# A change to a kernel

A Trainium2 kernel in Tile for eight cores. Each change is traced through the code before it is run; then its result is given, and at the end why.

## The inputs

From the reference program:

~~~python
D_MODEL = 1024
BATCH = 1
SEQ = 2048
DEPTH = 2
CHUNK = 64
D_MIX = D_MODEL
N_GROUPS = 4
GROUP_W = D_MIX // N_GROUPS
HEAD_DIM = 64
N_HEADS_G = GROUP_W // HEAD_DIM
FOX_BLOCK = 128
SWA_WINDOW = 128
SWA_CHUNKS = SWA_WINDOW // CHUNK
SWA_KV_HEADS = 2
KV_W = SWA_KV_HEADS * HEAD_DIM
RWKV_LORA = 64
RWKV_PRE = 3 * GROUP_W + 2 * RWKV_LORA
CONV_WIDTH = 3
ROPE_THETA = 10000.0
EPS = 1e-6
RWKV_LN_EPS = 64e-5
IN_COLS = (GROUP_W, GROUP_W, GROUP_W, N_HEADS_G, GROUP_W,
           RWKV_PRE, GROUP_W,
           GROUP_W, KV_W, KV_W, GROUP_W,
           GROUP_W, GROUP_W, GROUP_W, GROUP_W)
D_IN = 3 * GROUP_W + N_HEADS_G + GROUP_W + RWKV_PRE + GROUP_W + GROUP_W + 2 * KV_W + GROUP_W + 4 * GROUP_W
kernel_name = "hybrid_fox_rwkv7_swa_shortconv_trunk"
_drawn_inputs = setup_float32
def setup_float32(seed: int = 0) -> dict:
    key = jax.random.key(0)
    ks = jax.random.split(key, 24)
    f32 = jnp.float32
    L = DEPTH
    def nrm(k, shape, scale):
        return jax.random.normal(k, shape, f32) * scale
    return {
        "x": nrm(ks[0], (BATCH, SEQ, D_MODEL), 1.0),
        "norm_g": 1.0 + nrm(ks[1], (L, D_MODEL), 0.02),
        "w_in": nrm(ks[2], (L, D_MODEL, D_IN), D_MODEL ** -0.5),
        "fox_b_f": 2.0 + nrm(ks[3], (L, N_HEADS_G), 0.5),
        "fox_q_norm": 1.0 + nrm(ks[4], (L, HEAD_DIM), 0.02),
        "fox_k_norm": 1.0 + nrm(ks[5], (L, HEAD_DIM), 0.02),
        "rwkv_mu": jax.random.uniform(ks[6], (L, RWKV_PRE), f32),
        "rwkv_w0": -3.0 + nrm(ks[7], (L, GROUP_W), 0.5),
        "rwkv_w_up": nrm(ks[8], (L, RWKV_LORA, GROUP_W), 0.1 * RWKV_LORA ** -0.5),
        "rwkv_a0": nrm(ks[9], (L, GROUP_W), 0.1),
        "rwkv_a_up": nrm(ks[10], (L, RWKV_LORA, GROUP_W), 0.5 * RWKV_LORA ** -0.5),
        "rwkv_k_k": 0.85 + nrm(ks[11], (L, GROUP_W), 0.05),
        "rwkv_k_a": 1.0 + nrm(ks[12], (L, GROUP_W), 0.05),
        "rwkv_r_k": nrm(ks[13], (L, N_HEADS_G, HEAD_DIM), 0.1),
        "rwkv_ln_g": 1.0 + nrm(ks[14], (L, GROUP_W), 0.02),
        "rwkv_ln_b": nrm(ks[15], (L, GROUP_W), 0.02),
        "swa_sinks": nrm(ks[16], (L, N_HEADS_G), 0.5),
        "swa_q_norm": 1.0 + nrm(ks[17], (L, HEAD_DIM), 0.02),
        "swa_k_norm": 1.0 + nrm(ks[18], (L, HEAD_DIM), 0.02),
        "conv_w": nrm(ks[19], (L, CONV_WIDTH, GROUP_W), CONV_WIDTH ** -0.5),
        "w_out": nrm(ks[20], (L, D_MIX, D_MODEL), D_MIX ** -0.5),
    }
def setup_float32(seed=0):
    import zlib
    import numpy as np
    out = dict(_drawn_inputs(seed))
    spreads = {}
    factors = {'fox_q_norm': 8.0,
     'fox_k_norm': 8.0,
     'rwkv_w_up': 8.0,
     'rwkv_a0': 3.029,
     'rwkv_k_k': 4.39,
     'rwkv_ln_g': 7.222,
     'rwkv_ln_b': 6.724,
     'swa_sinks': 8.0,
     'swa_q_norm': 8.0,
     'swa_k_norm': 8.0}
    for name, (base, spread) in spreads.items():
        noise = np.random.default_rng([zlib.crc32(name.encode()), seed]).standard_normal(out[name].shape)
        drawn = base * np.exp(spread * noise) if base else spread * noise
        out[name] = __import__('jax').numpy.asarray(drawn.astype(out[name].dtype))
    for name, factor in factors.items():
        out[name] = (out[name] * factor).astype(out[name].dtype)
    return out
def setup_inputs():
    return {k: jnp.asarray(v).astype(jnp.bfloat16) for k, v in setup_float32(0).items()}
~~~

## The kernel

This version passes the check below. Parts that the changes do not touch are left out, as marked.

~~~python
import numpy as np
import ml_dtypes
import concourse.bass as bass
from concourse import mybir
BF = mybir.dt.bfloat16
H16 = mybir.dt.float16
F32 = mybir.dt.float32
AF = mybir.ActivationFunctionType
OP = mybir.AluOpType
AX = mybir.AxisListType
GROUPS = [list(range(8))]
NEG = -1.0e9
CDEC = float(np.exp(-0.5))
L = 2
def input_shard_spec():
    return {}
def _const_tables():
    i = np.arange(128)
    t, s = i[:, None], i[None, :]
    ident = (t == s).astype(np.float32)
# ... lines 21 to 43 left out
    cs = np.concatenate([np.cos(ang), np.sin(ang)], 1).astype(np.float32).reshape(16, 128, 64)
    frow = np.zeros((8, 2, 8, 2, 4, 128), np.float32)
    wpre = np.zeros((8, 128, 2, 8, 2), np.float32)
    smask = np.zeros((8, 128, 2, 192), np.float32)
    for c in range(8):
        for R in range(8):
# ... lines 50 to 68 left out
def kernel(tc, ins, outs):
    nc = tc.nc
    V, S, P, T = nc.vector, nc.scalar, nc.gpsimd, nc.tensor
    out = outs[0]
    table, cols, ctab_np, frow_np, smask_np = _const_tables()
    tab_d = nc.inline_tensor(table, name="ktab")
# ... lines 75 to 77 left out
    pid = nc.partition_id()
    from contextlib import ExitStack
    es = ExitStack()
    with es:
        cp = es.enter_context(tc.tile_pool(name="const", bufs=1))
        wp = es.enter_context(tc.tile_pool(name="wts", bufs=5))
        kp = es.enter_context(tc.tile_pool(name="work", bufs=1))
        pp = es.enter_context(tc.psum_pool(name="ps", bufs=2))
        def ct_(shape, dt, name):
            return cp.tile(shape, dt, name=name)
        def wt_(shape, dt, tag, bufs=1):
            return kp.tile(shape, dt, name=tag, tag=tag, bufs=bufs)
        def r2k(shape, dt):
            return kp.tile(shape, dt, name="r2k", tag="r2k", bufs=7)
        def q2k(shape, dt):
            return kp.tile(shape, dt, name="q2k", tag="q2k", bufs=4)
        def r1k(shape, dt):
            return kp.tile(shape, dt, name="r1k", tag="r1k", bufs=10)
        def ps_(shape, dt, tag):
            return pp.tile(shape, dt, name="ps_" + tag, tag=tag)
        xin = cp.tile([128, 2, 1024], BF, name="xin", tag="xbf")
        xr = ins["x"][0]
# ... lines 100 to 106 stand in the diff
        GCOLS = [
            [(1028, 1540)], [(1540, 1924)], [(512, 1028)], [(0, 512)], [(2180, 2692)],
            [(3204, 3716)], [(2948, 3204), (3716, 3972)], [(1924, 2180), (2692, 2948)],
        ]
        wload = [0]
        def load_g(l, gi):
            t = wp.tile([128, 8, 516], BF, name="wg", tag="wg")
            if gi < 8:
                pieces, src0 = GCOLS[gi], ins["w_in"][l]
            else:
                pieces, src0 = [((gi - 8) * 512, (gi - 7) * 512)], ins["w_out"][l]
            c = 0
            for (a, b) in pieces:
                src = src0[:, a:b].rearrange("(k p) n -> p k n", p=128)
                for q in range(2):
                    nc.sync.dma_start(t[:, 4 * q:4 * q + 4, c:c + b - a], src[:, 4 * q:4 * q + 4, :])
                c += b - a
            return t
        NR = 31
        prow = ct_([L * NR, 128], BF, "prow")
        r0 = 0
        PIDX = {}
        for nm, n in (("norm_g", 8), ("rwkv_mu", 7), ("rwkv_w0", 2), ("rwkv_a0", 2), ("rwkv_k_k", 2), ("rwkv_k_a", 2), ("rwkv_r_k", 2), ("conv_w", 6)):
            h_ = ins[nm]
            src = h_[:, :, :].rearrange("l a b -> (l a b)") if nm in ("rwkv_r_k", "conv_w") else h_[:, :].rearrange("l a -> (l a)")
            nc.sync.dma_start(prow[r0:r0 + L * n, :], src.rearrange("(r p) -> r p", p=128))
# ... lines 133 to 138 stand in the diff
        o = 0
        for nm, n in (("fox_b_f", 4), ("fox_q_norm", 64), ("fox_k_norm", 64), ("swa_q_norm", 64), ("swa_k_norm", 64), ("rwkv_ln_g", 256), ("rwkv_ln_b", 256), ("swa_sinks", 4)):
            nc.gpsimd.dma_start(brow[0:1, o:o + L * n], ins[nm][:, :].rearrange("l a -> (l a)").unsqueeze(0))
            for l in range(L):
                BIDX[nm, l] = (o + l * n, n)
            o += L * n
        ctab = ct_([128, 160], F32, "ctab")
        nc.gpsimd.dma_start(ctab[:], ctab_d[bass.ds(pid, 1), :, :].rearrange("a p n -> p (a n)"))
        cs = ctab[:, 0:128].rearrange("p (h n) -> p h n", h=2)
        wpre = ctab[:, 128:160].rearrange("p (h n) -> p h n", h=2)
        wupz = ct_([128, L, 2, 256], BF, "wupz")
        P.memset(wupz[:], 0.0)
        nc.gpsimd.dma_start(wupz[0:64, :, 0, :], ins["rwkv_w_up"][:, :, :].rearrange("l p n -> p l n"))
        nc.gpsimd.dma_start(wupz[64:128, :, 1, :], ins["rwkv_a_up"][:, :, :].rearrange("l p n -> p l n"))
        smask = ct_([128, 2, 192], BF, "smask")
        nc.gpsimd.dma_start(smask[:].rearrange("p a b -> p (a b)"), smask_d[bass.ds(pid, 1), :, :].rearrange("a p n -> p (a n)"))
# ... lines 155 to 161 stand in the diff
        HV = ct_([64, 10, 2, 128], H16, "HV")
        P.memset(HV[:], 0.0)
        pps = ps_([128, L * NR], BF, "a")
# ... lines 165 to 170 stand in the diff
        V.tensor_scalar(hb[:], prm[:], 0.5, None, op0=OP.mult)
        bc = ct_([128, L * NB], BF, "bc")
        for a in range(0, L * NB, 512):
            b = min(a + 512, L * NB)
            bps = ps_([128, 512], F32, "a")
            T.matmul(bps[:, 0:b - a], C("ones")[0:1, :], brow[0:1, a:b], start=True, stop=True)
            S.copy(bc[:, a:b], bps[:, 0:b - a])
        def B(nm, l):
            o, n = BIDX[nm, l]
            return bc[:, o:o + n]
        def PR(nm, l, i, src=None):
            j = PIDX[nm, l] + i
            return (src if src is not None else prm)[:, j:j + 1]
        smk = ct_([128, 4, 128], BF, "smk")
        P.memset(smk[:], 1.0)
        P.memset(smk[:, :, 0:1], 0.0)
        tri32 = ct_([128, 128], F32, "tri32")
        V.tensor_copy(tri32[:], C("m4")[:, 256:384])
        one32 = ct_([128, 128], F32, "one32")
        P.memset(one32[:], 1.0)
        id16 = ct_([128, 128], H16, "id16")
        V.tensor_copy(id16[:], C("ident"))
        id32 = ct_([128, 128], F32, "id32")
        V.tensor_copy(id32[:], C("ident"))
        QTk = ct_([128, 2, 4, 72], BF, "QTk")
# ... lines 196 to 199 left out
        KTk = ct_([128, 2, 4, 72], BF, "KTk")
        P.memset(KTk[:], 0.0)
        P.memset(KTk[:, :, :, 64:66], 1.0)
        VTk = ct_([128, 2, 4, 65], H16, "VTk")
        P.memset(VTk[:, :, :, 64:65], 1.0)
        ARz = ct_([128, 2, 2, 4, 128], BF, "ARz")
        P.memset(ARz[:], 0.0)
        Sbd = ct_([128, 2, 2, 128], BF, "Sbd")
        P.memset(Sbd[:], 0.0)
        Sall = ct_([128, 16, 2, 64], BF, "Sall")
        P.memset(Sall[:, 0], 0.0)
        I32 = mybir.dt.int32
        def rsqrt(dst, src, n, mul, eps, op0=OP.mult, op1=OP.add):
            x = wt_([128, n], F32, "rsx%d" % n, 2)
            y = wt_([128, n], F32, "rsy%d" % n, 2)
            t = wt_([128, n], F32, "rst%d" % n, 2)
            V.tensor_scalar(x[:], src, mul, eps, op0=op0, op1=op1)
            V.tensor_scalar(y[:].bitcast(I32), x[:].bitcast(I32), -0.5, float(0x5F3759DF), op0=OP.mult, op1=OP.add)
            V.tensor_scalar(x[:], x[:], -0.5, None, op0=OP.mult)
            for it in range(2):
                V.tensor_tensor(t[:], y[:], y[:], op=OP.mult)
                V.tensor_tensor(t[:], t[:], x[:], op=OP.mult)
# ... lines 222 to 228 stand in the diff
            with tc.high_priority(offset=None if l == 0 else 60):
                hT = wt_([128, 8, 2, 128], H16, "hT")
                ss = wt_([128, 2, 2], F32, "ss", 2)
                rs = wt_([128, 2], F32, "rs", 2)
                g0 = PIDX["norm_g", l]
                for h in range(2):
                    hn = q2k([128, 1024], H16)
                    for q in range(2):
# ... lines 237 to 250 stand in the diff
            def proj_tok(ps_ap, wt, c0, n, h):
                for k in range(8):
                    T.matmul(ps_ap, hT[:, k, h, :], wt[:, k, c0:c0 + n], start=(k == 0), stop=(k == 7))
            preE = kp.tile([128, 7, 2, 129], F32, name="preE", tag="plpre", bufs=1)
            pm = kp.tile([128, 7, 2, 128], F32, name="pm", tag="big8", bufs=1)
            for i0 in (0, 2, 4, 6):
                n = min(2, 7 - i0)
                pa = ps_([128, 2, 2, 128], F32, "a")
                for j in range(n):
                    proj_ch(pa[:, j].rearrange("p a b -> p (a b)"), wg[(i0 + j) // 4], (i0 + j) % 4 * 128)
# ... lines 261 to 266 stand in the diff
                pa = ps_([128, 512], F32, "a")
                proj_tok(pa[:, 0:260], wg[2], 0, 260, h)
                V.tensor_tensor(fl[:, h, :], pa[:, 256:260], B("fox_b_f", l), op=OP.add)
                S.copy(VTk[:, h, :, 0:64], pa[:, 0:256].rearrange("p (a b) -> p a b", a=4))
            fab = wt_([128, 2, 4], F32, "fab")
            S.activation(fab[:], fl[:], AF.Abs)
            S.activation(fab[:], fab[:], AF.Exp, scale=-1.0)
            S.activation(fab[:], fab[:], AF.Ln, bias=1.0)
            V.tensor_scalar(fl[:], fl[:], 0.0, None, op0=OP.min)
            V.tensor_tensor(logf[:], fl[:], fab[:], op=OP.subtract)
# ... lines 277 to 425 stand in the diff
                tha = r2k([128, 2, 2, 128], F32)
                for q, (th, nm) in enumerate(((thw, "rwkv_w0"), (tha, "rwkv_a0"))):
# ... lines 428 to 430 left out
                    for j in range(2):
                        S.activation(th[:, j].rearrange("p h t -> p (h t)"), pr[:, j], AF.Tanh, bias=PR(nm, l, j, hb), scale=0.5)
                sw = r2k([128, 4, 128], F32)
                V.tensor_scalar(sw[:], thw[:].rearrange("p j h t -> p (j h) t"), 0.5, 0.5, op0=OP.mult, op1=OP.add)
                Lc = r2k([128, 4, 128], F32)
                fl2 = "p a b -> p (a b)"
                V.tensor_tensor_scan(Lc[:].rearrange(fl2), smk[:].rearrange(fl2), sw[:].rearrange(fl2), 0.0, op0=OP.mult, op1=OP.add)
                eLm = wt_([128, 4], F32, "eLm")
                S.activation(eLm[:], Lc[:, :, 63], AF.Exp, scale=-CDEC)
                Lr = r2k([128, 4, 128], F32)
                V.tensor_tensor(Lr[:], Lc[:], bcast(Lc[:, :, 63], 128), op=OP.subtract)
# ... lines 442 to 494 left out
                for jh in range(4):
                    j, h = jh // 2, jh % 2
                    tp = ps_([128, 8, 128], BF, "r")
# ... lines 498 to 500 left out
                tp = ps_([128, 8, 128], H16, "r")
# ... lines 502 to 523 left out
                X = r2k([128, 8, 128], BF)
# ... lines 525 to 591 left out
                PL = kp.tile([128, 8, 2, 2, 192], BF, name="PL", tag="plpre", bufs=1)
                with tc.collective(replica_groups=GROUPS, shared_outs=[PL[:]], sems=1) as cc:
                    (sm,) = cc.sems
                    inc = cc.remote_dma_broadcast_einops(PL[:].rearrange("p r h j f -> p r (h j f)"), pay[:].rearrange("p h j f -> p (h j f)"), remote_sem=sm, repeat="R p f -> S p R f")
                    cc.wait_inc(sm, inc, acquire=[PL[:]])
# ... lines 597 to 624 left out
                for blk in range(15):
                    R, h = (blk, 0) if blk < 8 else (15 - blk, 1)
# ... lines 627 to 641 left out
                V.tensor_tensor(y[:], pr[:].rearrange("p a (b v) -> p (a b) v", b=2), Yl[:], op=OP.add)
                ysq = r2k([128, 8, 64], F32)
                S.activation(ysq[:], y[:], AF.Square)
                ym = wt_([128, 8], F32, "ym")
                yv = wt_([128, 8], F32, "yv")
                V.tensor_reduce(ym[:], y[:], axis=AX.X, op=OP.add)
                V.tensor_reduce(yv[:], ysq[:], axis=AX.X, op=OP.add)
# ... lines 649 to 651 left out
                V.scalar_tensor_tensor(yv[:], yv[:], 1.0 / 64, ym2[:], op0=OP.mult, op1=OP.subtract)
                yr = wt_([128, 8], F32, "yr")
                rsqrt(yr[:], yv[:], 8, 1.0, 64e-5)
                V.tensor_tensor(y[:], y[:], bcast(ym[:], 64), op=OP.subtract)
                V.tensor_tensor(y[:], y[:], bcast(yr[:], 64), op=OP.mult)
                yrw = wt_([128, 2, 256], H16, "yrw")
                yj = y[:].rearrange("p (j h b) v -> p h j (b v)", j=2, h=2)
                for h in range(2):
                    V.tensor_tensor(yj[:, h], yj[:, h], glg[:, h].rearrange("p (j c) -> p j c", j=2), op=OP.mult)
                    V.tensor_tensor(yrw[:, h].rearrange("p (j c) -> p j c", j=2), yj[:, h], gbj[:, h], op=OP.add)
# ... lines 662 to 683 stand in the diff
                mx = wt_([128, 4], F32, "mxs", 2)
                for kv in range(2):
                    V.tensor_reduce(mx[:, 2 * kv:2 * kv + 2], sm_[kv][:], axis=AX.X, op=OP.max)
                V.tensor_tensor(mx[:], mx[:], B("swa_sinks", l), op=OP.max)
# ... lines 688 to 690 left out
                pb = q2k([128, 4, 192], H16)
                for hd in range(4):
                    S.activation(pb[:, hd], sm_[hd // 2][:, hd % 2], AF.Exp, bias=nm_[:, hd:hd + 1], accum_out=dn[:, hd:hd + 1])
                es_ = wt_([128, 4], F32, "ess", 2)
                V.tensor_tensor(es_[:], nm_[:], B("swa_sinks", l), op=OP.add)
                S.activation(es_[:], es_[:], AF.Exp)
                V.tensor_tensor(dn[:], dn[:], es_[:], op=OP.add)
# ... lines 698 to 710 stand in the diff
                    T.matmul(pa[:, hd], pT[0:64, 4 + hd], svh[:, h, 64 * kv:64 * kv + 64], start=False, stop=True)
# ... lines 712 to 742 stand in the diff
            for h in range(2):
                O = ps_([128, 4, 65], F32, "o")
                for hd in range(4):
                    items = [(KT[0:69, h, hd, :], VTk[:, h, hd, :], True)]
                    items += [(KA[0:71, R, 0, hd, :], VA[:, R, 0, hd, :], False) for R in range(7 + h)]
                    if h:
                        items += [(KA[0:71, R, 1, hd, :], VA[:, R, 1, hd, :], False) for R in range(1, 8)]
                    for i in range(0, len(items), 4):
                        pa = ps_([128, 4, 128], F32, "s")
                        pt = wt_([128, 4, 128], H16, "pt", 3)
                        for e in range(4):
                            kx, vx, diag = items[i + e]
                            if diag:
                                T.matmul(pa[:, e], C("ident"), C("mkq"), start=True, stop=False)
                            nr = 69 if diag else 71
                            T.matmul(pa[:, e], kx, QT[0:nr, h, hd, :], start=not diag, stop=True)
                        S.activation(pt[:], pa[:], AF.Exp)
                        for e in range(4):
                            n = i + e
                            T.matmul(O[:, hd, :], pt[:, e, :], items[n][1], start=(n == 0), stop=(n == len(items) - 1))
# ... lines 763 to 767 left out
                tp = ps_([128, 8, 128], H16, "s")
# ... lines 769 to 773 left out
                        evs = [wp.tile([128, 8, 516], BF, name="wg", tag="wg")[:, :, 0:512] for q in range(2)]
# ... lines 775 to 781 left out
                if last:
                    og = out[0].rearrange("(b p) n -> p b n", p=128)
                    with tc.collective(replica_groups=GROUPS, shared_outs=evs, sems=2) as cc:
                        incs = [cc.remote_dma_broadcast_einops(evs[q], xn[:, h, q * 512:(q + 1) * 512], remote_sem=cc.sems[q], repeat="R p f -> S p R f") for q in range(2)]
                        for q in range(2):
                            cc.wait_inc(cc.sems[q], incs[q], acquire=[evs[q]])
# ... lines 788 to 794 left out
            x_cur = xn
~~~

## The check

Each version is built for the chip and then run in the instruction-level simulator with its race detector on. The run must end, and the outputs must be finite and agree with the reference within bounds. A version can fail by a data race, a semaphore race, a deadlock, NaN or inf, wrong values, a read of memory that it has not written, or a refusal by the build. The simulator fills memory that was never written with NaN and refuses most reads of bytes that still belong to an earlier tile. Tile gives a tile its slot at its first write; tiles of one tag take their slots in the order in which the code first writes them, while other ready work may be reordered; a deadlock over slots is found when the kernel is built.

## Change 1, to the kernel above

~~~diff
--- before.py
+++ after.py
@@ -100,7 +100,6 @@
         nc.sync.dma_start(xin[:, 0, :], xr[bass.ds(pid * 128, 128), :])
         nc.sync.dma_start(xin[:, 1, :], xr[bass.ds((15 - pid) * 128, 128), :])
         tab = ct_([128, table.shape[1]], BF, "tab")
-        nc.sync.dma_start(tab[:], tab_d[:, :])
         def C(name):
             o, n = cols[name]
             return tab[:, o:o + n]
@@ -133,6 +132,7 @@
             for l in range(L):
                 PIDX[nm, l] = r0 + l * n
             r0 += L * n
+        nc.sync.dma_start(tab[:], tab_d[:, :])
         NB = 64 * 4 + 512 + 8
         brow = kp.tile([1, L * NB], BF, name="brow", tag="big8", bufs=1)
         BIDX = {}
@@ -155,7 +155,8 @@
         KA = ct_([72, 8, 2, 4, 128], BF, "KA")
         VA = ct_([128, 8, 2, 4, 65], H16, "VA")
         nc.gpsimd.dma_start(KA[69:71].rearrange("p a b c d -> p (a b c d)"), frow_d[bass.ds(pid, 1), :, :].rearrange("a p n -> p (a n)"))
-        EA = ct_([128, 10, 2, 11], F32, "EA")
+        EA = ct_([128, 10, 2, 7], F32, "EA")
+        EF = ct_([128, 8, 2, 4], F32, "EF")
         P.memset(EA[:], 0.0)
         HK = ct_([128, 10, 2, 68], H16, "HK")
         P.memset(HK[:], 0.0)
@@ -165,6 +166,8 @@
         T.transpose(pps[:], prow[:], C("ident")[0:L * NR, 0:L * NR])
         prm = ct_([128, L * NR], F32, "prm")
         V.tensor_copy(prm[:], pps[:])
+        c2 = ct_([128, L * NR], F32, "c2")
+        V.tensor_scalar(c2[:], prm[:], 2.0, None, op0=OP.mult)
         omu = ct_([128, L * NR], F32, "omu")
         V.tensor_scalar(omu[:], prm[:], -1.0, 1.0, op0=OP.mult, op1=OP.add)
         hb = ct_([128, L * NR], F32, "hb")
@@ -222,7 +225,7 @@
                 V.scalar_tensor_tensor(dst if it == 1 else y[:], t[:], 1.5, y[:], op0=OP.add, op1=OP.mult)
         def bcast(ap, n):
             return ap.unsqueeze(ap.ndim).to_broadcast(list(ap.shape) + [n])
-        PRI = 420
+        PRI = 600
         x_cur = xin
         for l in range(L):
             wg = [load_g(l, gi) for gi in range(10)]
@@ -237,14 +240,21 @@
                         S.activation(hn[:, q * 512:q * 512 + 512], x_cur[:, h, q * 512:q * 512 + 512], AF.Square, scale=1.0 / 32, accum_out=ss[:, h, q:q + 1])
                     rsqrt(rs[:, h:h + 1], ss[:, h, 0:1], 1, ss[:, h, 1:2], 1e-6, op0=OP.add)
                     hn = q2k([128, 1024], H16)
-                    if h == 0:
-                        V.tensor_scalar(hn[:], x_cur[:, h, :], rs[:, h:h + 1], None, op0=OP.mult)
-                    else:
-                        S.activation(hn[:], x_cur[:, h, :], AF.Copy, scale=rs[:, h:h + 1])
+                    V.tensor_scalar(hn[:], x_cur[:, h, :], rs[:, h:h + 1], None, op0=OP.mult)
                     tp = ps_([128, 8, 128], H16, "s")
                     for k in range(8):
                         T.transpose(tp[:, k, :], hn[:, k * 128:(k + 1) * 128], id16[:])
                     V.tensor_tensor(hT[:, :, h, :], tp[:], bcast(prm[:, g0:g0 + 8], 128), op=OP.mult)
+            ropet = {}
+            for nm in ("swa_k_norm", "swa_q_norm"):
+                wv = B(nm, l).rearrange("p (i d) -> p i d", i=2)
+                ctb = wt_([128, 2, 2, 32], F32, "ctb" + nm)
+                stb = wt_([128, 2, 2, 32], F32, "stb" + nm)
+                for h in range(2):
+                    V.tensor_tensor(ctb[:, h], cs[:, h, 0:32].unsqueeze(1).to_broadcast([128, 2, 32]), wv, op=OP.mult)
+                V.scalar_tensor_tensor(stb[:, :, 0], cs[:, :, 32:64], -1.0, wv[:, 1:2].to_broadcast([128, 2, 32]), op0=OP.mult, op1=OP.mult)
+                V.tensor_tensor(stb[:, :, 1], cs[:, :, 32:64], wv[:, 0:1].to_broadcast([128, 2, 32]), op=OP.mult)
+                ropet[nm] = (ctb, stb)
             def proj_ch(ps_ap, wt, c0):
                 for k in range(8):
                     T.matmul(ps_ap, wt[:, k, c0:c0 + 128], hT[:, k].rearrange("p a b -> p (a b)"), start=(k == 0), stop=(k == 7))
@@ -261,6 +271,15 @@
                 S.copy(preE[:, i0:i0 + n, :, 1:129], pa[:, 0:n])
                 for j in range(n):
                     S.activation(pm[:, i0 + j], pa[:, j], AF.Copy, scale=PR("rwkv_mu", l, i0 + j, omu))
+            ea = wt_([128, 2, 7], F32, "ea")
+            V.tensor_copy(ea[:], preE[:, :, :, 128].rearrange("p i h -> p h i"))
+            with tc.collective(replica_groups=GROUPS, shared_outs=[EA[:, 1:9]], sems=1) as cc:
+                (sm,) = cc.sems
+                inc = cc.remote_dma_broadcast_einops(EA[:, 1:9], ea[:], remote_sem=sm, repeat="R p h f -> S p R h f")
+                cc.wait_inc(sm, inc, acquire=[EA[:, 1:9]])
+            P.tensor_copy(EA[:, 9, 1], EA[:, 8, 0])
+            P.tensor_copy(preE[:, :, 0, 0], EA[:, bass.ds(pid, 1), 0, :].rearrange("p a b -> p (a b)"))
+            P.tensor_copy(preE[:, :, 1, 0], EA[:, bass.ds(pid + 2, 1), 1, :].rearrange("p a b -> p (a b)"))
             logf = wt_([128, 2, 4], F32, "logf")
             fl = wt_([128, 2, 4], F32, "fl")
             for h in range(2):
@@ -277,149 +296,146 @@
             fps = ps_([128, 2, 8], F32, "r")
             T.matmul(fps[:, 0, :], tri32[:], logf[:].rearrange("p a b -> p (a b)"), start=True, stop=True)
             T.matmul(fps[:, 1, :], one32[:], logf[:].rearrange("p a b -> p (a b)"), start=True, stop=True)
-            ea = wt_([128, 2, 11], F32, "ea")
-            V.tensor_copy(ea[:, :, 7:11], fps[:, 1, :].rearrange("p (a b) -> p a b", a=2))
-            V.tensor_copy(ea[:, :, 0:7], preE[:, :, :, 128].rearrange("p i h -> p h i"))
+            ef = wt_([128, 2, 4], F32, "ef")
+            V.tensor_copy(ef[:], fps[:, 1, :].rearrange("p (a b) -> p a b", a=2))
             Fc = wt_([128, 2, 4], F32, "Fc")
             V.tensor_copy(Fc[:], fps[:, 0, :].rearrange("p (a b) -> p a b", a=2))
-            with tc.collective(replica_groups=GROUPS, shared_outs=[EA[:, 1:9]], sems=1) as cc:
+            with tc.collective(replica_groups=GROUPS, shared_outs=[EF[:]], sems=1) as cc:
                 (sm,) = cc.sems
-                inc = cc.remote_dma_broadcast_einops(EA[:, 1:9], ea[:], remote_sem=sm, repeat="R p h f -> S p R h f")
-                cc.wait_inc(sm, inc, acquire=[EA[:, 1:9]])
-            P.tensor_copy(EA[:, 9, 1, 0:7], EA[:, 8, 0, 0:7])
-            P.tensor_copy(preE[:, :, 0, 0], EA[:, bass.ds(pid, 1), 0, 0:7].rearrange("p a b -> p (a b)"))
-            P.tensor_copy(preE[:, :, 1, 0], EA[:, bass.ds(pid + 2, 1), 1, 0:7].rearrange("p a b -> p (a b)"))
-            off = wt_([128, 2, 4], F32, "off")
-            offt = wt_([128, 2, 4, 16], F32, "offt")
-            totv = EA[:, 1:9, :, 7:11].rearrange("p r h f -> p f r h")
-            for h in range(2):
-                V.tensor_tensor(offt[:, h].rearrange("p f (r h) -> p f r h", r=8), totv, wpre[:, h].rearrange("p (r h) -> p r h", r=8).unsqueeze(1).to_broadcast([128, 4, 8, 2]), op=OP.mult)
-            V.tensor_reduce(off[:], offt[:], axis=AX.X, op=OP.add)
-            V.tensor_tensor(Fc[:], Fc[:], off[:], op=OP.add)
-            V.tensor_scalar(Fc[:], Fc[:], -1.0, None, op0=OP.mult)
-            V.tensor_copy(KTk[:, :, :, 66], Fc[:])
-            V.tensor_tensor(Fc[:], Fc[:], KTk[:, :, :, 66], op=OP.subtract)
-            V.tensor_copy(KTk[:, :, :, 67], Fc[:])
-            V.tensor_tensor(Fc[:], Fc[:], KTk[:, :, :, 67], op=OP.subtract)
-            V.tensor_copy(KTk[:, :, :, 68], Fc[:])
-            def gate2(dst, wt, c0):
-                pa = ps_([128, 2, 256], F32, "a")
-                for h in range(2):
-                    proj_tok(pa[:, h], wt, c0, 256, h)
-                tg = q2k([128, 2, 256], F32)
-                S.activation(tg[:], pa[:], AF.Tanh, scale=0.5)
-                V.scalar_tensor_tensor(dst[:], tg[:], 1.0, pa[:], op0=OP.add, op1=OP.mult)
+                inc = cc.remote_dma_broadcast_einops(EF[:], ef[:], remote_sem=sm, repeat="R p h f -> S p R h f")
+                cc.wait_inc(sm, inc, acquire=[EF[:]])
             gf = wt_([128, 2, 256], H16, "gf")
             gr = wt_([128, 2, 256], H16, "gr")
             gs = wt_([128, 2, 256], H16, "gs")
+            def gate2(dst, wt, c0):
+                pa = ps_([128, 2, 256], F32, "a")
+                for h in range(2):
+                    proj_tok(pa[:, h], wt, c0, 256, h)
+                tg = q2k([128, 2, 2, 256], H16)
+                S.activation(tg[:, 0], pa[:], AF.Tanh, scale=0.5)
+                S.copy(tg[:, 1], pa[:])
+                P.tensor_tensor(dst[:], tg[:, 0], tg[:, 1], op=OP.mult)
+                P.tensor_tensor(dst[:], dst[:], tg[:, 1], op=OP.add)
             gate2(gf, wg[2], 260)
-            rawF = wt_([128, 2, 8, 64], H16, "rawF")
-            rawS = wt_([128, 2, 8, 64], H16, "rawS")
-            sF = wt_([128, 2, 8], F32, "sF")
-            sS = wt_([128, 2, 6], F32, "sS")
-            for raw, sx, wt, nh in ((rawF, sF, wg[3], 8), (rawS, sS, wg[4], 6)):
-                for h in range(2):
-                    pa = ps_([128, 8, 64], F32, "a")
-                    proj_tok(pa[:].rearrange("p a b -> p (a b)"), wt, 0, 512, h)
-                    S.copy(raw[:, h], pa[:])
-                    sq = q2k([128, 8, 64], F32)
-                    S.activation(sq[:, 0:nh], pa[:, 0:nh], AF.Square)
-                    V.tensor_reduce(sx[:, h], sq[:, 0:nh], axis=AX.X, op=OP.add)
-            rF = wt_([128, 2, 8], F32, "rF")
-            rsqrt(rF[:].rearrange("p a b -> p (a b)"), sF[:].rearrange("p a b -> p (a b)"), 16, 1.0 / 64, 1e-6)
-            V.tensor_scalar(rF[:, :, 0:4], rF[:, :, 0:4], 0.125, None, op0=OP.mult)
-            for h in range(2):
-                qn = q2k([128, 8, 64], F32)
-                V.tensor_tensor(qn[:], rawF[:, h], bcast(rF[:, h], 64), op=OP.mult)
-                V.tensor_tensor(KTk[:, h, :, 0:64], qn[:, 4:8], B("fox_k_norm", l).unsqueeze(1).to_broadcast([128, 4, 64]), op=OP.mult)
-                V.tensor_tensor(QTk[:, h, :, 0:64], qn[:, 0:4], B("fox_q_norm", l).unsqueeze(1).to_broadcast([128, 4, 64]), op=OP.mult)
-            P.memset(QTk[:, :, :, 64:66], 0.0)
-            QT = wt_([72, 2, 4, 128], BF, "QT")
-            KT = wt_([72, 2, 4, 128], BF, "KT")
-            def transp(dst, srct):
-                tp = ps_([128, 8, 128], BF, "s")
-                for h in range(2):
-                    for hd in range(4):
-                        T.transpose(tp[0:72, h * 4 + hd, :], srct[:, h, hd, :], C("ident"))
-                V.tensor_copy(dst[:].rearrange("p a b c -> p (a b) c"), tp[0:72])
-            transp(KT, KTk)
-            transp(QT, QTk)
-            with tc.collective(replica_groups=GROUPS, shared_outs=[KA[0:69], VA[:]], sems=1) as cc:
-                (sm,) = cc.sems
-                i1 = cc.remote_dma_broadcast_einops(KA[0:69].rearrange("p r h a b -> p r (h a b)"), KT[0:69].rearrange("p h a b -> p (h a b)"), remote_sem=sm, repeat="R p f -> S p R f")
-                i2 = cc.remote_dma_broadcast_einops(VA[:].rearrange("p r h a b -> p r (h a b)"), VTk[:].rearrange("p h a b -> p (h a b)"), remote_sem=sm, repeat="R p f -> S p R f")
-                cc.wait_inc(sm, i1 + i2, acquire=[KA[0:69], VA[:]])
-            sqT = wt_([128, 2, 2, 128], H16, "sqT")
-            hkp = wt_([128, 2, 68], H16, "hkp")
-            skT = wt_([128, 2, 192], H16, "skT")
-            rS = wt_([128, 2, 6], F32, "rS")
-            rsqrt(rS[:].rearrange("p a b -> p (a b)"), sS[:].rearrange("p a b -> p (a b)"), 12, 1.0 / 64, 1e-6)
-            rot = q2k([128, 2, 6, 64], H16)
-            for nm, a, b in (("swa_k_norm", 4, 6), ("swa_q_norm", 0, 4)):
-                n = b - a
-                wv = B(nm, l).rearrange("p (i d) -> p i d", i=2)
-                ctb = wt_([128, 2, 2, 32], F32, "ctb")
-                stb = wt_([128, 2, 2, 32], F32, "stb")
-                for h in range(2):
-                    V.tensor_tensor(ctb[:, h], cs[:, h, 0:32].unsqueeze(1).to_broadcast([128, 2, 32]), wv, op=OP.mult)
-                V.scalar_tensor_tensor(stb[:, :, 0], cs[:, :, 32:64], -1.0, wv[:, 1:2].to_broadcast([128, 2, 32]), op0=OP.mult, op1=OP.mult)
-                V.tensor_tensor(stb[:, :, 1], cs[:, :, 32:64], wv[:, 0:1].to_broadcast([128, 2, 32]), op=OP.mult)
-                for h in range(2):
-                    ra = q2k([128, 4, 2, 32], F32)
-                    rb = q2k([128, 4, 2, 32], F32)
-                    rv = rawS[:, h, a:b].rearrange("p n (i d) -> p n i d", i=2)
-                    E_ = V if a else P
-                    E_.tensor_tensor(ra[:, 0:n], rv, ctb[:, h].unsqueeze(1).to_broadcast([128, n, 2, 32]), op=OP.mult)
-                    for i in range(2):
-                        E_.tensor_tensor(rb[:, 0:n, i], rv[:, :, 1 - i], stb[:, h, i].unsqueeze(1).to_broadcast([128, n, 32]), op=OP.mult)
-                    E_.tensor_tensor(ra[:, 0:n], ra[:, 0:n], rb[:, 0:n], op=OP.add)
-                    dst = rot[:, h, 4:6].unsqueeze(1) if a else rot[:, h, 0:4].rearrange("p (i k) d -> p k i d", i=2)
-                    k = 1 if a else 2
-                    V.tensor_tensor(dst, ra[:, 0:n].rearrange("p (k i) e d -> p k i (e d)", k=k), rS[:, h, a:b].rearrange("p (k i) -> p k i", k=k).unsqueeze(3).to_broadcast([128, k, n // k, 64]), op=OP.mult)
-            for h in range(2):
-                tp = ps_([128, 8, 128], H16, "s")
-                for j in range(3):
-                    T.transpose(tp[:, j, :], rot[:, h, 2 * j:2 * j + 2, :].rearrange("p a b -> p (a b)"), id16[:])
-                S.copy(sqT[:, h], tp[:, 0:2])
-                V.tensor_copy(skT[:, h, 64:192], tp[:, 2])
-            V.tensor_copy(hkp[:, :, 0:64], skT[:, :, 128:192])
-            u = wt_([128, 2, 2, 130], H16, "u")
-            for j in range(2):
-                pa = ps_([128, 2, 256], F32, "a")
-                proj_ch(pa[:, 0], wg[5], 256 + j * 128)
-                proj_ch(pa[:, 1], wg[5], j * 128)
-                cx = wt_([128, 256], H16, "cx", 2)
-                S.copy(cx[:], pa[:, 0])
-                V.tensor_tensor(u[:, j, :, 2:130], pa[:, 1].rearrange("p (h t) -> p h t", h=2), cx[:].rearrange("p (h t) -> p h t", h=2), op=OP.mult)
-            bg = wt_([128, 2, 2, 128], H16, "bg")
-            for j in range(2):
-                pa = ps_([128, 2, 2, 128], F32, "a")
-                proj_ch(pa[:, 0].rearrange("p a b -> p (a b)"), wg[6], j * 128)
-                proj_ch(pa[:, 1].rearrange("p a b -> p (a b)"), wg[6], 256 + j * 128)
-                tg = q2k([128, 2, 2, 128], F32)
-                S.activation(tg[:, 0], pa[:, 1], AF.Tanh, scale=0.5)
-                V.scalar_tensor_tensor(tg[:, 1], tg[:, 0], 1.0, pa[:, 1], op0=OP.add, op1=OP.mult)
-                V.scalar_tensor_tensor(bg[:, j], pa[:, 0], 0.5, tg[:, 1], op0=OP.mult, op1=OP.mult)
-            gate2(gr, wg[7], 0)
-            gate2(gs, wg[7], 256)
-            V.tensor_copy(hkp[:, :, 64:68].rearrange("p h (j t) -> p j h t", j=2), u[:, :, :, 128:130])
-            with tc.collective(replica_groups=GROUPS, shared_outs=[HK[:, 1:9], HV[:, 1:9]], sems=1) as cc:
-                (sm,) = cc.sems
-                i1 = cc.remote_dma_broadcast_einops(HK[:, 1:9], hkp[:], remote_sem=sm, repeat="R p h f -> S p R h f")
-                i2 = cc.remote_dma_broadcast_einops(HV[:, 1:9], rawS[64:128, :, 6:8].rearrange("p h a b -> p h (a b)"), remote_sem=sm, repeat="R p h f -> S p R h f")
-                cc.wait_inc(sm, i1 + i2, acquire=[HK[:, 1:9], HV[:, 1:9]])
-            S.copy(HK[:, 9, 1], HK[:, 8, 0])
-            S.copy(HV[:, 9, 1], HV[:, 8, 0])
-            svh = wt_([64, 2, 128], H16, "svh")
-            for h in range(2):
-                ix = pid if h == 0 else pid + 2
-                S.copy(skT[:, h, 0:64], HK[:, bass.ds(ix, 1), h, 0:64].rearrange("p a b -> p (a b)"))
-                S.copy(u[:, :, h, 0:2], HK[:, bass.ds(ix, 1), h, 64:68].rearrange("p a (j t) -> p (a j) t", j=2))
-                S.copy(svh[:, h, :], HV[:, bass.ds(ix, 1), h, :].rearrange("p a b -> p (a b)"))
+            xs = wt_([128, 7, 2, 128], H16, "xs")
             with tc.high_priority(offset=PRI):
-                xs = wt_([128, 7, 2, 128], H16, "xs")
                 for i in (6, 2, 3, 0, 1, 4, 5):
-                    V.scalar_tensor_tensor(xs[:, i], preE[:, i, :, 0:128], PR("rwkv_mu", l, i), pm[:, i], op0=OP.mult, op1=OP.add)
+                    xi = V.scalar_tensor_tensor(xs[:, i], preE[:, i, :, 0:128], PR("rwkv_mu", l, i), pm[:, i], op0=OP.mult, op1=OP.add)
+            with tc.issue_after(xi.ins):
+                rawF = wt_([128, 2, 8, 64], H16, "rawF")
+                rawS = wt_([128, 2, 8, 64], H16, "rawS")
+                sF = wt_([128, 2, 8], F32, "sF")
+                sS = wt_([128, 2, 6], F32, "sS")
+                for raw, sx, wt, nh in ((rawF, sF, wg[3], 8), (rawS, sS, wg[4], 6)):
+                    for h in range(2):
+                        pa = ps_([128, 8, 64], F32, "a")
+                        proj_tok(pa[:].rearrange("p a b -> p (a b)"), wt, 0, 512, h)
+                        S.copy(raw[:, h], pa[:])
+                        sq = q2k([128, 8, 64], F32)
+                        S.activation(sq[:, 0:nh], pa[:, 0:nh], AF.Square)
+                        V.tensor_reduce(sx[:, h], sq[:, 0:nh], axis=AX.X, op=OP.add)
+                rF = wt_([128, 2, 8], F32, "rF")
+                rsqrt(rF[:].rearrange("p a b -> p (a b)"), sF[:].rearrange("p a b -> p (a b)"), 16, 1.0 / 64, 1e-6)
+                V.tensor_scalar(rF[:, :, 0:4], rF[:, :, 0:4], 0.125, None, op0=OP.mult)
+                for h in range(2):
+                    qn = q2k([128, 8, 64], F32)
+                    V.tensor_tensor(qn[:], rawF[:, h], bcast(rF[:, h], 64), op=OP.mult)
+                    V.tensor_tensor(KTk[:, h, :, 0:64], qn[:, 4:8], B("fox_k_norm", l).unsqueeze(1).to_broadcast([128, 4, 64]), op=OP.mult)
+                    V.tensor_tensor(QTk[:, h, :, 0:64], qn[:, 0:4], B("fox_q_norm", l).unsqueeze(1).to_broadcast([128, 4, 64]), op=OP.mult)
+                off = wt_([128, 2, 4], F32, "off")
+                offt = wt_([128, 2, 4, 16], F32, "offt")
+                totv = EF[:].rearrange("p r h f -> p f r h")
+                for h in range(2):
+                    V.tensor_tensor(offt[:, h].rearrange("p f (r h) -> p f r h", r=8), totv, wpre[:, h].rearrange("p (r h) -> p r h", r=8).unsqueeze(1).to_broadcast([128, 4, 8, 2]), op=OP.mult)
+                V.tensor_reduce(off[:], offt[:], axis=AX.X, op=OP.add)
+                V.tensor_tensor(Fc[:], Fc[:], off[:], op=OP.add)
+                V.tensor_scalar(Fc[:], Fc[:], -1.0, None, op0=OP.mult)
+                V.tensor_copy(KTk[:, :, :, 66], Fc[:])
+                V.tensor_tensor(Fc[:], Fc[:], KTk[:, :, :, 66], op=OP.subtract)
+                V.tensor_copy(KTk[:, :, :, 67], Fc[:])
+                V.tensor_tensor(Fc[:], Fc[:], KTk[:, :, :, 67], op=OP.subtract)
+                V.tensor_copy(KTk[:, :, :, 68], Fc[:])
+                P.memset(QTk[:, :, :, 64:66], 0.0)
+                QT = wt_([72, 2, 4, 128], BF, "QT")
+                KT = wt_([72, 2, 4, 128], BF, "KT")
+                def transp(dst, srct):
+                    tp = ps_([128, 8, 128], BF, "s")
+                    for h in range(2):
+                        for hd in range(4):
+                            T.transpose(tp[0:72, h * 4 + hd, :], srct[:, h, hd, :], C("ident"))
+                    V.tensor_copy(dst[:].rearrange("p a b c -> p (a b) c"), tp[0:72])
+                transp(KT, KTk)
+                transp(QT, QTk)
+                with tc.collective(replica_groups=GROUPS, shared_outs=[KA[0:69], VA[:]], sems=1) as cc:
+                    (sm,) = cc.sems
+                    i1 = cc.remote_dma_broadcast_einops(KA[0:69].rearrange("p r h a b -> p r (h a b)"), KT[0:69].rearrange("p h a b -> p (h a b)"), remote_sem=sm, repeat="R p f -> S p R f")
+                    i2 = cc.remote_dma_broadcast_einops(VA[:].rearrange("p r h a b -> p r (h a b)"), VTk[:].rearrange("p h a b -> p (h a b)"), remote_sem=sm, repeat="R p f -> S p R f")
+                    cc.wait_inc(sm, i1 + i2, acquire=[KA[0:69], VA[:]])
+                sqT = wt_([128, 2, 2, 128], H16, "sqT")
+                hkp = wt_([128, 2, 68], H16, "hkp")
+                skT = wt_([128, 2, 192], H16, "skT")
+                rS = wt_([128, 2, 6], F32, "rS")
+                rsqrt(rS[:].rearrange("p a b -> p (a b)"), sS[:].rearrange("p a b -> p (a b)"), 12, 1.0 / 64, 1e-6)
+                rot = q2k([128, 2, 6, 64], H16)
+                for nm, a, b in (("swa_k_norm", 4, 6), ("swa_q_norm", 0, 4)):
+                    n = b - a
+                    wv = B(nm, l).rearrange("p (i d) -> p i d", i=2)
+                    ctb, stb = ropet[nm]
+                    for h in range(2):
+                        ra = q2k([128, 4, 2, 32], F32)
+                        rb = q2k([128, 4, 2, 32], F32)
+                        rv = rawS[:, h, a:b].rearrange("p n (i d) -> p n i d", i=2)
+                        E_ = P
+                        E_.tensor_tensor(ra[:, 0:n], rv, ctb[:, h].unsqueeze(1).to_broadcast([128, n, 2, 32]), op=OP.mult)
+                        for i in range(2):
+                            E_.tensor_tensor(rb[:, 0:n, i], rv[:, :, 1 - i], stb[:, h, i].unsqueeze(1).to_broadcast([128, n, 32]), op=OP.mult)
+                        E_.tensor_tensor(ra[:, 0:n], ra[:, 0:n], rb[:, 0:n], op=OP.add)
+                        dst = rot[:, h, 4:6].unsqueeze(1) if a else rot[:, h, 0:4].rearrange("p (i k) d -> p k i d", i=2)
+                        k = 1 if a else 2
+                        V.tensor_tensor(dst, ra[:, 0:n].rearrange("p (k i) e d -> p k i (e d)", k=k), rS[:, h, a:b].rearrange("p (k i) -> p k i", k=k).unsqueeze(3).to_broadcast([128, k, n // k, 64]), op=OP.mult)
+                for h in range(2):
+                    tp = ps_([128, 8, 128], H16, "s")
+                    for j in range(3):
+                        T.transpose(tp[:, j, :], rot[:, h, 2 * j:2 * j + 2, :].rearrange("p a b -> p (a b)"), id16[:])
+                    S.copy(sqT[:, h], tp[:, 0:2])
+                    V.tensor_copy(skT[:, h, 64:192], tp[:, 2])
+                V.tensor_copy(hkp[:, :, 0:64], skT[:, :, 128:192])
+                u = wt_([128, 2, 2, 130], H16, "u")
+                for j in range(2):
+                    pa = ps_([128, 2, 256], F32, "a")
+                    proj_ch(pa[:, 0], wg[5], 256 + j * 128)
+                    proj_ch(pa[:, 1], wg[5], j * 128)
+                    cx = wt_([128, 256], H16, "cx", 2)
+                    S.copy(cx[:], pa[:, 0])
+                    V.tensor_tensor(u[:, j, :, 2:130], pa[:, 1].rearrange("p (h t) -> p h t", h=2), cx[:].rearrange("p (h t) -> p h t", h=2), op=OP.mult)
+                bg = wt_([128, 2, 2, 128], H16, "bg")
+                for j in range(2):
+                    pa = ps_([128, 2, 2, 128], F32, "a")
+                    proj_ch(pa[:, 0].rearrange("p a b -> p (a b)"), wg[6], j * 128)
+                    proj_ch(pa[:, 1].rearrange("p a b -> p (a b)"), wg[6], 256 + j * 128)
+                    tg = q2k([128, 4, 2, 128], H16)
+                    S.activation(tg[:, 0], pa[:, 1], AF.Tanh, scale=0.5)
+                    S.activation(tg[:, 1:3], pa[:], AF.Copy, scale=0.5)
+                    P.tensor_tensor(tg[:, 3], tg[:, 0], tg[:, 2], op=OP.mult)
+                    P.tensor_tensor(tg[:, 3], tg[:, 3], tg[:, 2], op=OP.add)
+                    P.tensor_tensor(bg[:, j], tg[:, 3], tg[:, 1], op=OP.mult)
+                gate2(gr, wg[7], 0)
+                gate2(gs, wg[7], 256)
+                V.tensor_copy(hkp[:, :, 64:68].rearrange("p h (j t) -> p j h t", j=2), u[:, :, :, 128:130])
+                with tc.collective(replica_groups=GROUPS, shared_outs=[HK[:, 1:9], HV[:, 1:9]], sems=1) as cc:
+                    (sm,) = cc.sems
+                    i1 = cc.remote_dma_broadcast_einops(HK[:, 1:9], hkp[:], remote_sem=sm, repeat="R p h f -> S p R h f")
+                    i2 = cc.remote_dma_broadcast_einops(HV[:, 1:9], rawS[64:128, :, 6:8].rearrange("p h a b -> p h (a b)"), remote_sem=sm, repeat="R p h f -> S p R h f")
+                    cc.wait_inc(sm, i1 + i2, acquire=[HK[:, 1:9], HV[:, 1:9]])
+                S.copy(HK[:, 9, 1], HK[:, 8, 0])
+                S.copy(HV[:, 9, 1], HV[:, 8, 0])
+                svh = wt_([64, 2, 128], H16, "svh")
+                for h in range(2):
+                    ix = pid if h == 0 else pid + 2
+                    S.copy(skT[:, h, 0:64], HK[:, bass.ds(ix, 1), h, 0:64].rearrange("p a b -> p (a b)"))
+                    S.copy(u[:, :, h, 0:2], HK[:, bass.ds(ix, 1), h, 64:68].rearrange("p a (j t) -> p (a j) t", j=2))
+                    S.copy(svh[:, h, :], HV[:, bass.ds(ix, 1), h, :].rearrange("p a b -> p (a b)"))
+            with tc.high_priority(offset=PRI):
                 xsl = xs[:, 6].rearrange("p h t -> p (h t)")
                 S.activation(xsl[0:64], xsl[0:64], AF.Tanh)
                 thw = r2k([128, 2, 2, 128], F32)
@@ -662,22 +678,46 @@
             mT = wt_([128, 8, 2, 128], H16, "mT")
             for j in range(2):
                 yc = q2k([128, 2, 128], F32)
-                V.tensor_scalar(yc[:], u[:, j, :, 0:128], PR("conv_w", l, j), None, op0=OP.mult)
-                V.scalar_tensor_tensor(yc[:], u[:, j, :, 1:129], PR("conv_w", l, 2 + j), yc[:], op0=OP.mult, op1=OP.add)
-                V.scalar_tensor_tensor(yc[:], u[:, j, :, 2:130], PR("conv_w", l, 4 + j), yc[:], op0=OP.mult, op1=OP.add)
-                V.tensor_tensor(mT[:, 6 + j], yc[:], bg[:, j], op=OP.mult)
+                P.tensor_scalar(yc[:], u[:, j, :, 0:128], PR("conv_w", l, j, c2), None, op0=OP.mult)
+                P.scalar_tensor_tensor(yc[:], u[:, j, :, 1:129], PR("conv_w", l, 2 + j, c2), yc[:], op0=OP.mult, op1=OP.add)
+                P.scalar_tensor_tensor(yc[:], u[:, j, :, 2:130], PR("conv_w", l, 4 + j, c2), yc[:], op0=OP.mult, op1=OP.add)
+                P.tensor_tensor(mT[:, 6 + j], yc[:], bg[:, j], op=OP.mult)
             def to_mT(src, k0, tag="s"):
                 tp = ps_([128, 8, 128], H16, tag)
                 for h in range(2):
                     for k in range(2):
                         T.transpose(tp[:, k * 2 + h, :], src[:, h, k * 128:(k + 1) * 128], id16[:])
                 S.copy(mT[:, k0:k0 + 2].rearrange("p k h t -> p (k h) t"), tp[:, 0:4])
+            to_mT(yrw, 2, "r")
+            mxp = wt_([128, 2, 4, 6], F32, "mxp")
+            V.memset(mxp[:], -3.0e38)
+            cm = wt_([128, 2, 4], F32, "cm")
+            for h in range(2):
+                pa = ps_([128, 4, 128], F32, "s")
+                for hd in range(4):
+                    T.matmul(pa[:, hd], C("ident"), C("mqk"), start=True, stop=False)
+                    T.matmul(pa[:, hd], QT[0:69, h, hd, :], KT[0:69, h, hd, :], start=False, stop=True)
+                V.tensor_reduce(mxp[:, h, :, 0], pa[:], axis=AX.X, op=OP.max)
+                grp = [(0, 0, 4), (0, 4, 7)] if h == 0 else [(0, 0, 4), (0, 4, 8), (1, 1, 5), (1, 5, 8)]
+                for hd in range(4):
+                    for gi, (kh, a, b) in enumerate(grp):
+                        pa = ps_([128, 4, 128], F32, "s")
+                        T.matmul(pa[:, 0:b - a], QT[0:71, h, hd, :], KA[0:71, a:b, kh, hd, :], start=True, stop=True)
+                        V.tensor_reduce(mxp[:, h, hd, 1 + gi:2 + gi], pa[:, 0:b - a], axis=AX.XY, op=OP.max)
+                V.tensor_reduce(cm[:, h], mxp[:, h], axis=AX.X, op=OP.max, negate=True)
+                V.tensor_copy(QTk[:, h, :, 64], cm[:, h])
+                V.tensor_tensor(cm[:, h], cm[:, h], QTk[:, h, :, 64], op=OP.subtract)
+                V.tensor_copy(QTk[:, h, :, 65], cm[:, h])
+                tp = ps_([128, 8, 128], BF, "s")
+                for hd in range(4):
+                    T.transpose(tp[0:72, hd, :], QTk[:, h, hd, :], C("ident"))
+                V.tensor_copy(QT[64:66, h], tp[64:66, 0:4])
             ysw = wt_([128, 2, 256], H16, "ysw")
             for h in range(2):
                 sm_ = [q2k([128, 2, 192], F32) for _ in range(2)]
                 for kv in range(2):
                     sl = slice(64 * kv, 64 * kv + 64)
-                    pa = ps_([128, 2, 192], F32, "s")
+                    pa = ps_([128, 2, 192], F32, "a")
                     for i in range(2):
                         T.matmul(pa[:, i], sqT[sl, h, i, :], skT[sl, h, :], start=True, stop=True)
                     V.scalar_tensor_tensor(sm_[kv][:], pa[:], 0.125, smask[:, h].unsqueeze(1).to_broadcast([128, 2, 192]), op0=OP.mult, op1=OP.add)
@@ -698,13 +738,13 @@
                 rc_ = wt_([128, 4], F32, "rcs", 2)
                 V.reciprocal(rc_[:], dn[:])
                 pT = q2k([128, 8, 128], H16)
-                tp = ps_([128, 8, 128], H16, "s")
+                tp = ps_([128, 8, 128], H16, "a")
                 for hd in range(4):
                     T.transpose(tp[:, hd, :], pb[:, hd, 64:192], id16[:])
                     T.transpose(tp[0:64, 4 + hd, :], pb[:, hd, 0:64], id16[:])
                 V.tensor_copy(pT[:, 0:4], tp[:, 0:4])
                 V.tensor_copy(pT[0:64, 4:8], tp[0:64, 4:8])
-                pa = ps_([128, 4, 64], F32, "s")
+                pa = ps_([128, 4, 64], F32, "a")
                 for hd in range(4):
                     kv = hd // 2
                     T.matmul(pa[:, hd], pT[:, hd], rawS[:, h, 6 + kv, :], start=True, stop=False)
@@ -712,31 +752,7 @@
                 yo = q2k([128, 4, 64], F32)
                 V.tensor_tensor(yo[:], pa[:], bcast(rc_[:], 64), op=OP.mult)
                 V.scalar_tensor_tensor(ysw[:, h].rearrange("p (a b) -> p a b", a=4), yo[:], 0.5, gs[:, h].rearrange("p (a b) -> p a b", a=4), op0=OP.mult, op1=OP.mult)
-            to_mT(ysw, 4)
-            to_mT(yrw, 2, "r")
-            mxp = wt_([128, 2, 4, 6], F32, "mxp")
-            V.memset(mxp[:], -3.0e38)
-            cm = wt_([128, 2, 4], F32, "cm")
-            for h in range(2):
-                pa = ps_([128, 4, 128], F32, "a")
-                for hd in range(4):
-                    T.matmul(pa[:, hd], C("ident"), C("mqk"), start=True, stop=False)
-                    T.matmul(pa[:, hd], QT[0:69, h, hd, :], KT[0:69, h, hd, :], start=False, stop=True)
-                V.tensor_reduce(mxp[:, h, :, 0], pa[:], axis=AX.X, op=OP.max)
-                grp = [(0, 0, 4), (0, 4, 7)] if h == 0 else [(0, 0, 4), (0, 4, 8), (1, 1, 5), (1, 5, 8)]
-                for hd in range(4):
-                    for gi, (kh, a, b) in enumerate(grp):
-                        pa = ps_([128, 4, 128], F32, "a")
-                        T.matmul(pa[:, 0:b - a], QT[0:71, h, hd, :], KA[0:71, a:b, kh, hd, :], start=True, stop=True)
-                        V.tensor_reduce(mxp[:, h, hd, 1 + gi:2 + gi], pa[:, 0:b - a], axis=AX.XY, op=OP.max)
-                V.tensor_reduce(cm[:, h], mxp[:, h], axis=AX.X, op=OP.max, negate=True)
-                V.tensor_copy(QTk[:, h, :, 64], cm[:, h])
-                V.tensor_tensor(cm[:, h], cm[:, h], QTk[:, h, :, 64], op=OP.subtract)
-                V.tensor_copy(QTk[:, h, :, 65], cm[:, h])
-                tp = ps_([128, 8, 128], BF, "a")
-                for hd in range(4):
-                    T.transpose(tp[0:72, hd, :], QTk[:, h, hd, :], C("ident"))
-                V.tensor_copy(QT[64:66, h], tp[64:66, 0:4])
+            to_mT(ysw, 4, "a")
             last = l == L - 1
             xn = cp.tile([128, 2, 1024], BF, name="xnl", tag="xbf") if last else ct_([128, 2, 1024], H16, "xn0")
             yfx = wt_([128, 2, 256], H16, "yfx")
~~~

### Trace

1. Hunks in order.
- The `tab` load moves below the `prow` loads.
- `EA` shrinks from 11 to 7 wide; new `EF` is [128,8,2,4] F32.
- New `c2` = 2·`prm`. `PRI` goes from 420 to 600.
- `hn` for h=1 moves from ScalarE to VectorE.
- `ctb`/`stb` become four tagged tiles, built before the projections.
- The `EA` exchange moves ahead of the `logf` work; the totals get their own exchange into `EF`.
- `gate2` and the `bg` code pass PSUM through ScalarE into `q2k` tiles, then multiply on GpSimd.
- `xs` moves up; a long stretch sits inside `tc.issue_after(xi.ins)`. The rope multiplies all go to GpSimd.
- The conv taps move to GpSimd with `c2`.
- The `mxp` section moves before SWA and takes tag "s"; SWA and its `to_mT` take tag "a".

2. `tab`: is it read before its load? `C(name)` is only a slice. The first printed read is `T.transpose(pps[:], prow[:], C("ident")...)`, after the new DMA line. The `ones`, `m4` and `ident` reads come later still. Tile sees the write first in code order.

3. `EA`: source `ea` is [128,2,7], fed by `preE[:, :, :, 128]` as p h i, so all 14 elements are written. The destination `EA[:, 1:9]` is [128,8,2,7], contiguous in slots 1 to 8. Core 0, h=0 reads slot 0, zero from `P.memset(EA[:], 0.0)`. Core 3 reads slot 3, which holds rank 2. Core 7, h=1 reads slot 9, filled by `EA[:, 9, 1]` = `EA[:, 8, 0]`. Core 0, h=1 reads slot 2, rank 1. Every slice has 7 columns, matching `preE[:, :, 0, 0]`.

4. `EF`: no memset exists. Is any of it read unwritten? The broadcast covers R=0..7, h=0..1, f=0..3, which is all of [128,8,2,4]. The wait is `cc.wait_inc(sm, inc, acquire=[EF[:]])`, and the only printed read is `totv`. `ef` is filled from `fps[:, 1, :]`, 8 columns as 2×4. In layer 1 a peer could write `EF` while layer 0 still reads it; `EF` is declared in `shared_outs`, and a collective carries ready signals that its peers wait for. `totv` as p f r h against `wpre` viewed [128,4,8,2] agrees in shape.

5. `preE` columns 0. All seven `xs` instructions read `preE[:, i, :, 0:128]`. The two `P.tensor_copy` lines into `preE[:, :, 0, 0]` and `[:, :, 1, 0]` precede them in code, so the high priority cannot lift `xs` above that dependency. `preE` column 128 is read into `ea` before and is not altered.

6. Does `issue_after` close a cycle? `xi` ends as the i=5 instruction. It needs `preE`, `pm` and the EA exchange; the exchange needs `ea` and the projections. None of those is inside the block. VectorE instructions inside queue behind `xi`; TensorE, ScalarE and GpSimd ones get no edge. A collective's ready signals are exempt. So the added edges all run from later code to earlier code, and `xs` needs no slot held by the block: its tag `xs` is its own, last released in the previous layer.

7. `q2k`, four slots. The order of first writes is: `tg` of gf, four `sq`, two `qn`, then `ra`, `rb`, `rot`, then `ra`, `rb` and so on. `sq` tiles free after a VectorE reduce behind `xi`, which needs no `q2k` slot. First rope trip: `ra`, `rb`, then `rot` at its first write, three slots. Middle trip: `rot` plus `ra`, `rb`. Last trip: the same, at most `rot` and three others with the next trip waiting on a release that depends only on earlier code. In SWA, `sm_` takes two, `pb` a third, `pT` the fourth; `sm_` frees after the Exp. `yo` takes a freed slot. It closes.

8. Sizes: `tg` [128,2,2,256] H16 is 2·2·256·2 = 2048 bytes; [128,4,2,128] H16 is also 2048. Both fit the `q2k` slot. Net SBUF growth is about 1024 for rope, 248 for `c2`, 256 for `EF`, less 320 for `EA`; the total cannot be formed from printed lines.

9. PSUM: tags a, r, s, o by two bufs are eight banks, unchanged. With the swap, SWA `pa` [128,2,192] F32 is 1536 bytes, `tp` [128,8,128] H16 2048, `mxp` `pa` 2048. Each is consumed before the second successor is needed: kv=0 is read by `V.scalar_tensor_tensor`, kv=1 likewise, then `tp`, then `pa`, then the `to_mT` tile. GpSimd cannot touch PSUM: do the moved operations? `gate2` uses `tg` and `dst`, `bg` uses `tg`, rope uses `rawS` and tables, conv uses `u`, `c2`, `yc`, `bg`. All are SBUF.

10. Gate values. `dst` = tanh(g/2)·g + g, equal to the old (tanh+1)·g. For `bg`: `tg[:, 1:3]` is half of `pa`, so `tg[:, 3]` = tanh·g/2 + g/2 = silu(g), and `bg` = silu(g)·pa0/2. The old `bg` was pa0·silu(g), so a factor of 2 is missing. Is it restored? `PR("conv_w", l, j, c2)` uses doubled taps in all three conv lines, and only `mT[:, 6 + j]` is printed as reading `bg`. That closes it to fp16 rounding.

11. Rope tables: written with `wv` of the same norm name and read through `ropet[nm]`; the separate tags keep both alive. `wt_` has one buf, so layer 1's write waits for layer 0's GpSimd readers, all earlier code.

12. `mxp` moved: `QT` rows 64:66 must be zero for the first scores. `P.memset(QTk[:, :, :, 64:66], 0.0)` precedes `transp(QT, QTk)`; the later copy to `QT[64:66, h]` comes after that half's reductions. SWA touches neither `QT` nor `QTk`. `to_mT(yrw, 2, "r")` follows the printed `yrw` writes and the `mT` definition.

13. GpSimd legality: `P.scalar_tensor_tensor` and `P.tensor_scalar` with an F32 [128,1] scalar are new on that engine. The Trainium skill describes elementwise work there as slower, bars PSUM, and does not say whether this opcode runs there. The operands are SBUF F32 and H16, all starting at partition 0. This stays the residual risk.

14. GpSimd chains: the Trainium skill warns that a Pool instruction reading partitions another core wrote in the preceding one may be stale. Here `tg`, `ra`, `yc` and `EA[:, 9, 1]` are re-read on the same partitions, and Tile places the waits.

15. No fault was found on the printed lines. The riskiest new access is the unseeded `EF`, closed by the eight-rank broadcast and `acquire=[EF[:]]`; the less certain point is the GpSimd three-operand instruction. The forecast is that the version passes, with a build refusal as the main alternative.

Verdict before the run: it passes the check (chance of passing: 75 in 100).

### Result

The version was refused by the build.

~~~text
ValueError: I-1452: Engine Pool is invalid for TensorScalarPtr instruction. Must be DVE. A scalar_tensor_tensor runs only on the Vector engine (DVE), and the compiler refuses the program. Use nc.vector.scalar_tensor_tensor
~~~

## Trying a fix

Step 13 left this open. The message refuses engine Pool for a TensorScalarPtr instruction, here a scalar_tensor_tensor, and says that it must be on DVE. Change 1 put two such lines on Pool in the conv loop: `P.scalar_tensor_tensor(yc[:], u[:, j, :, 1:129], ...)` and the one that reads `u[:, j, :, 2:130]`. With `for j in range(2)` and two layers they trace 8 instructions. Every other printed scalar_tensor_tensor is issued on `V`. A repair can issue both taps on VectorE. The scalar stays `PR("conv_w", l, ..., c2)`, because `bg` still lacks the factor of 2. The `P.tensor_scalar` and the final `P.tensor_tensor` are not the operation named, so they stay on GpSimd. Splitting each tap into a multiply and an add on GpSimd would need room for each product.

~~~diff
--- before.py
+++ after.py
@@ -680,6 +680,6 @@
                 yc = q2k([128, 2, 128], F32)
                 P.tensor_scalar(yc[:], u[:, j, :, 0:128], PR("conv_w", l, j, c2), None, op0=OP.mult)
-                P.scalar_tensor_tensor(yc[:], u[:, j, :, 1:129], PR("conv_w", l, 2 + j, c2), yc[:], op0=OP.mult, op1=OP.add)
-                P.scalar_tensor_tensor(yc[:], u[:, j, :, 2:130], PR("conv_w", l, 4 + j, c2), yc[:], op0=OP.mult, op1=OP.add)
+                V.scalar_tensor_tensor(yc[:], u[:, j, :, 1:129], PR("conv_w", l, 2 + j, c2), yc[:], op0=OP.mult, op1=OP.add)
+                V.scalar_tensor_tensor(yc[:], u[:, j, :, 2:130], PR("conv_w", l, 4 + j, c2), yc[:], op0=OP.mult, op1=OP.add)
                 P.tensor_tensor(mT[:, 6 + j], yc[:], bg[:, j], op=OP.mult)
             def to_mT(src, k0, tag="s"):
~~~

Both taps return to the engine that ran them before the change, with the same tiles, slots and doubled coefficients, and Tile orders the crossings between GpSimd and VectorE on `yc`. No space is added. The refusal may have hidden a later one: `P.tensor_scalar` also takes a pointer scalar, the SBUF total is not printed in full, and the reordered slots and exchanges have not yet been simulated. A pass is still the likelier result. Chance of passing: 77 in 100.

The patched version was refused by the build.

~~~text
ValueError: Not enough space for pool "work" with 100.1875 kb per partition, max_allocated=0 in MemoryType.SB. There was 99.96875 kb per partition left
Pool allocated at kernel.py:84
~~~

### A second try, on top of the first

The first try stands: the Pool refusal is gone and a lack of SBUF that it hid now shows. Pool `work` needs 100.1875 kb per partition where 99.96875 kb is left, so it is 0.21875 kb, 224 bytes, short. In `work`, change 1 turned two 512-byte rope tables into four, 1024 bytes more. In `const`, `EF` adds 256 bytes and `c2`, 62 F32 columns, adds 248, 256 when padded, while `EA` gives back 320. A repair has to free 224 bytes. `c2` alone does. A `c2` of only the 12 `conv_w` columns would free 192, too little. The three conv lines are the only printed readers of those `prm` columns, so doubling them in place keeps the factor that `bg` lacks. The four rope tables stay, as the change intended.

~~~diff
--- before.py
+++ after.py
@@ -167,6 +167,6 @@
         prm = ct_([128, L * NR], F32, "prm")
         V.tensor_copy(prm[:], pps[:])
-        c2 = ct_([128, L * NR], F32, "c2")
-        V.tensor_scalar(c2[:], prm[:], 2.0, None, op0=OP.mult)
+        cw0 = PIDX["conv_w", 0]
+        V.tensor_scalar(prm[:, cw0:cw0 + L * 6], prm[:, cw0:cw0 + L * 6], 2.0, None, op0=OP.mult)
         omu = ct_([128, L * NR], F32, "omu")
         V.tensor_scalar(omu[:], prm[:], -1.0, 1.0, op0=OP.mult, op1=OP.add)
@@ -679,7 +679,7 @@
             for j in range(2):
                 yc = q2k([128, 2, 128], F32)
-                P.tensor_scalar(yc[:], u[:, j, :, 0:128], PR("conv_w", l, j, c2), None, op0=OP.mult)
-                V.scalar_tensor_tensor(yc[:], u[:, j, :, 1:129], PR("conv_w", l, 2 + j, c2), yc[:], op0=OP.mult, op1=OP.add)
-                V.scalar_tensor_tensor(yc[:], u[:, j, :, 2:130], PR("conv_w", l, 4 + j, c2), yc[:], op0=OP.mult, op1=OP.add)
+                P.tensor_scalar(yc[:], u[:, j, :, 0:128], PR("conv_w", l, j), None, op0=OP.mult)
+                V.scalar_tensor_tensor(yc[:], u[:, j, :, 1:129], PR("conv_w", l, 2 + j), yc[:], op0=OP.mult, op1=OP.add)
+                V.scalar_tensor_tensor(yc[:], u[:, j, :, 2:130], PR("conv_w", l, 4 + j), yc[:], op0=OP.mult, op1=OP.add)
                 P.tensor_tensor(mT[:, 6 + j], yc[:], bg[:, j], op=OP.mult)
             def to_mT(src, k0, tag="s"):
~~~

Removing `c2` frees 256 bytes with padding, so 100.21875 kb are left for the 100.1875 kb needed, a margin of 32 bytes. The doubling is exact in F32, covers both layers' 12 contiguous columns and comes before every tap. `omu` and `hb` take doubled `conv_w` columns, which no printed line reads. Slots, exchanges and race checks are still untested for this order, and a deadlock or a race could yet show, but a pass is likelier. Chance of passing: 77 in 100.

The patched version passed the check.

The pass confirms that the taps build on VectorE, that `P.tensor_scalar` with a pointer scalar builds on Pool, and that the space suffices; the patched version was not run on a chip. It cures both faults and gives up only the move of two taps to GpSimd and the separate `c2`. The second try's "the only printed readers of those `prm` columns" is false: `omu` and `hb` also read `prm[:]`, though no printed line uses their `conv_w` columns.

## Why change 1 failed

The rule comes from the build's message: a scalar_tensor_tensor is accepted on VectorE alone. Before the change the prefix `V.` protected the second and third conv lines. The second refusal rests on a budget rule: the `const`, `wts` and `work` pools share one SBUF partition, so each tile added to `const` under a tag of its own leaves less for `work`. Before the change two rope tables in place of four, and no `c2` or `EF`, kept the sum within it.

On a chip. The build refuses this version, so no program exists and nothing reaches a chip.

The trace in hindsight. Step 13 reached the place of the first fault. It checked memory, dtype and partition, and left the engine's support for the opcode as residual risk, so support was assumed because no prohibition had been found. The diff shows the prefix changing from `V.` to `P.` on this call, so engine legality was the first question; that the answer is no comes from the message. Step 15 then called `EF` the riskiest new access and forecast a pass, with a build refusal as the main alternative, and that alternative came.

Step 8 reached the place of the second fault. Its four terms are right and give 1208 bytes of growth, 1216 with `c2` padded. It left out `ea`, from 88 to 56 bytes, and `ef`, 32, which cancel. It said rightly that the total could not be formed from printed lines, but neither step 13 nor step 15 carried that open total into the risks. The second message supplies it: 1216 bytes of growth overran by 224, so the kernel before the change had 992 bytes to spare.

Step 7 counts SWA rightly: five `q2k` tiles per half, two in `sm_`, then `pb`, `pT` and `yo`, with `yo` in a slot released first. Its list of first writes is incomplete: per layer it leaves out the four `hn` tiles, the four `tg` tiles of `bg`, `gr` and `gs`, the two `yc`, and the two `yo` of the fox loop.

To carry over. When an instruction is moved to another engine by changing its prefix, check that the engine accepts that instruction, as well as its memory and dtypes: `scalar_tensor_tensor` is refused on GpSimd, while `tensor_tensor` and `tensor_scalar` build there with the ops used here. Carry SBUF growth with an unknown total as a risk of its own, since one refusal can hide another.
